# A change to a kernel

A Trainium2 kernel in raw Bass. Each change is traced through the code before it is run; then its result is given, and at the end why.

## The inputs

From the reference program:

~~~python
D_MODEL = 2048
BATCH = 1
SEQ = 256
DEPTH = 1
EPS = 1e-6
SSD_WIDTH = D_MODEL // 2
SSD_HEAD_DIM = 64
SSD_HEADS = SSD_WIDTH // SSD_HEAD_DIM
SSD_GROUPS = 2
SSD_STATE = 128
SSD_CONV = 4
SSD_CHUNK = 128
ATT_WIDTH = D_MODEL - SSD_WIDTH
ATT_HEAD_DIM = 128
ATT_HEADS = ATT_WIDTH // ATT_HEAD_DIM
ATT_KV_HEADS = 4
IDX_HEADS = 16
IDX_HEAD_DIM = 64
IDX_TOPK_MAX = 256
Q_BLOCK = 128
D_FF = 4 * D_MODEL
MIX_WIDTH = SSD_WIDTH + ATT_WIDTH
DT_COL_SCALE = 0.1
N_Z = SSD_WIDTH
N_BC = SSD_GROUPS * SSD_STATE
CONV_CH = SSD_WIDTH + 2 * N_BC
N_DT = SSD_HEADS
N_Q = ATT_HEADS * ATT_HEAD_DIM
N_KV = ATT_KV_HEADS * ATT_HEAD_DIM
N_QI = IDX_HEADS * IDX_HEAD_DIM
N_KI = IDX_HEAD_DIM
N_WI = IDX_HEADS
IN_SIZES = (N_Z, CONV_CH, N_DT, N_Q, N_KV, N_KV, N_QI, N_KI, N_WI)
IN_WIDTH = N_Z + CONV_CH + N_DT + N_Q + 2 * N_KV + N_QI + N_KI + N_WI
N_MIXERS = 4
FOX_HEADS = 16
FOX_HEAD_DIM = D_MODEL // FOX_HEADS
LRU_WIDTH = 2688
LRU_BLOCKS = 16
CONV_WIDTH = 4
LRU_C = 8.0
def setup_inputs(seed=0):
    out = dict(first_inputs(seed))
    for name, value in second_inputs(seed + 1).items():
        if name != "x":
            out[name + "_2"] = value
    return out
def setup_inputs(seed=0):
    import zlib
    import numpy as np
    out = dict(_drawn_inputs(seed))
    spreads = {}
    factors = {'conv_b': 6.945,
     'g_ssd': 12.521,
     'g_q': 8.0,
     'g_k': 8.0,
     'g_kidx': 4.6,
     'g_mlp': 3.274,
     'fox_b_f_2': 24.48,
     'norm_g_2': 8.0}
    for name, (base, spread) in spreads.items():
        noise = np.random.default_rng([zlib.crc32(name.encode()), seed]).standard_normal(out[name].shape)
        drawn = base * np.exp(spread * noise) if base else spread * noise
        out[name] = __import__('jax').numpy.asarray(drawn.astype(out[name].dtype))
    for name, factor in factors.items():
        out[name] = (out[name] * factor).astype(out[name].dtype)
    return out
~~~

## The kernel

This version passes the check below. Parts that the changes do not touch are left out, as marked.

~~~python
from contextlib import ExitStack
import concourse.bass as bass
from concourse import mybir
P = 128
TOK = 256
NT = TOK // P
D = 2048
KT = D // P
EPS = 1e-6
NEG = -1e30
SSD_W, HEADS_S, HD_S, GROUPS, STATE, TAPS = 1024, 16, 64, 2, 128, 4
HPG = HEADS_S // GROUPS
# ... lines 13 to 26 left out
W_SMALL = W_KW + HEADS_S
HEADS_F = 16
# ... lines 29 to 31 left out
DOWN = D // 512
HT = HALF // P
# ... lines 34 to 39 left out
UNITS = (3, 6, 8, 11, 14)
# ... lines 41 to 46 left out
AX = mybir.AxisListType.X
SCALE = HD ** -0.5
PARAMS = TAPS * 12 + 14
def hybrid_then_fox(nc, x, g_mix, w_in, conv_w, conv_b, dt_bias, a_log, d_skip, g_ssd, g_q, g_k,
# ... lines 51 to 53 left out
    with ctx:
        def sem(name):
            return ctx.enter_context(nc.semaphore(name))
        def sb(name, shape, dt=F32):
            return ctx.enter_context(nc.sbuf_tensor(name, shape, dt))
        ident = sb("ident", [P, P])
        junk = sb("junk", [P, 512], BF16)
        ssq = sb("ssq", [P, NT, 4])
        gT = sb("gT", [P, 4 * KT])
        rstd = sb("rstd", [P, 6, NT])
        def lined_up(at):
            return -(-at // LINE) * LINE
        arena = lined_up(nc.sbuf_base)
        def region(start, *layers):
            end = start
            for layer in layers:
                at = start
                for name, shape, dt in layer:
                    T[name] = nc.alloc_sbuf_tensor_at(name, shape, dt, offset=at)
                    size = 2 if dt == BF16 else 4
                    for n in shape[1:]:
                        size *= n
                    at += -(-size // 32) * 32
                end = max(end, at)
            assert end <= nc.sbuf_usable_end
            return end
        T = {}
        def combinations(start, at, n):
            low = region(start, [("CH" + at, [P, n, 4, P], F32R)])
# ... lines 83 to 94 stand in the diff
        at = region(arena, [("SM", [P, NT, W_SMALL], F32), ("VB", [P, 3 * HEADS_S + HD_I], F32),
                            ("PR", [PARAMS + 3 * KT, P], F32), ("PC", [P, PARAMS], F32),
# ... lines 97 to 104 left out
        low = region(at, [("NHm", [P, KT, W_SMALL], F32R)])
        region(low, [("NRm", [P, KT, W_SMALL], F32)], [("NLm", [P, KT, W_SMALL], F32R)])
        at = region(at3, [("RCm", [P, TOK], F32), ("SMT", [W_SMALL, TOK], F32)], [("XDD", [P, SSD_W], F32)],
                    [("ST", [P, GROUPS, 512], F32)])
        at = region(at, [("U", [P, CONV_CH // P, TAPS - 1 + TOK], F32)],
                    [("Q", [P, NT, HEADS_A * HD], F32), ("K", [P, NT, KV_A * HD], F32)],
                    [("Z", [P, NT, SSD_W], F32)])
        at = region(at, [("QI", [P, HEADS_I // 2, TOK], F32), ("R", [P, 2, 512], F32)],
                    [("QT", [P, HEADS_A, TOK], F32), ("KTt", [P, KV_A, TOK], F32)])
        at = region(at, [("KI2", [P, NT, 2 * HD_I], F32), ("KIT", [P, TOK], F32), ("SC", [P, 3 * P], F32),
                         ("WK", [P, TOK], F32), ("GT", [P, TOK], F32), ("EQ", [P, TOK], F32),
                         ("CS", [P, TOK], F32), ("M8", [P, 8], F32)],
                    [("Lm", [P, 4, 3 * P], F32), ("V", [P, NT, KV_A * HD], F32)])
        combinations(arena, "b", 4)
        at = region(arena, [("HB", [P, NT, D], F32)], [("FQ", [P, HEADS_F, TOK], F32)])
        low = region(at, [("hh", [P, HT, TOK], F32R), ("hl", [P, HT, TOK], F32R), ("RB", [P, 2, 512], F32)])
        combinations(low, "g", 1)
        region(at, [("G1", [P, D], F32)])
        at = region(at, [("FK", [P, HEADS_F, TOK], F32)])
        low = region(at, [("NHf", [P, KT, HEADS_F], F32R)])
        region(low, [("NRf", [P, KT, HEADS_F], F32)], [("NLf", [P, KT, HEADS_F], F32R)])
        low = region(at, [("FV", [P, NT, D], F32), ("PTf", [P, HEADS_F, 3 * P], F32)])
# ... lines 127 to 137 left out
        HB, FQ, hh, hl, RB, FK, G1, FV, PTf = (T[n] for n in "HB FQ hh hl RB FK G1 FV PTf".split())
# ... lines 139 to 141 left out
        FST, G = T["FST"], T["G"]
# ... lines 143 to 145 left out
        bank = [ctx.enter_context(nc.psum_tensor(f"bank{i}", [P, 512], F32)) for i in range(8)]
        acc = [[bank[0], bank[1]], [bank[2], bank[3]]]
# ... lines 148 to 151 left out
        chunk_used = sem("chunk_used")
        acc_freed = [[sem(f"acc_freed{p}{b}") for b in range(2)] for p in range(2)]
# ... lines 154 to 174 left out
        mixed_part = sem("mixed_part")
        mixed_sums = sem("mixed_sums")
        mixed_high = sem("mixed_high")
# ... lines 178 to 183 left out
        sum_ready = sem("sum_ready")
        ssq_ready = sem("ssq_ready")
        var_ready = sem("var_ready")
# ... lines 187 to 189 left out
        piece_landed = [sem(f"piece_landed{k}") for k in range(KT)]
# ... lines 191 to 193 left out
        xh_ready = sem("xh_ready")
# ... lines 195 to 201 left out
        tail_summed = sem("tail_summed")
        tail_squared = sem("tail_squared")
# ... lines 204 to 209 stand in the diff
            "oh_ready", "fqk_part", "fqk_ready", "conv_start", "conv_done", "silu_done",
            "dt_a", "dt_b", "adt_ready", "decay_in", "m_ready",
# ... lines 212 to 218 left out
        FOX = [("fq", 0), ("fk", D)]
# ... lines 220 to 223 left out
        B_WIN, O_WIN = 0, 0
# ... lines 225 to 231 left out
        B_FOX, O_FOX = B_M1 + 2 * B_HALF, O_M1 + O_HALF + O_DOWN[1] + DOWN
        def fox_acc(n):
            return O_FOX + (2 * n - (1 if n else 0) if n <= 8 else 7 + n)
        B_FOUT, O_FOUT = B_FOX + len(FOX), fox_acc(len(FOX))
        B_M2, O_M2 = B_FOUT + DOWN, O_FOUT + DOWN
# ... lines 237 to 242 left out
        PHASES = {b: (1, 1) for b in narrow_chunks}
        PHASES.update((b, (3, 0)) for b in wide_chunks)
# ... lines 245 to 250 left out
        def slot(buffer, b, j):
            high, low = PHASES.get((b, j), PHASES.get(b, (0, 0)))
# ... lines 253 to 307 left out
        def after_slot(b, s):
            return 4 * b + s + 1
        def score_heads(g):
# ... lines 311 to 317 stand in the diff
        def wait_full(eng, name):
            b, n = uses[name]
# ... lines 320 to 323 left out
        def wait_free(eng, name):
            b, n = uses[name]
            if n:
                eng.wait_ge(side_free[b], n)
        def full(ins, name):
            ins.then_inc(side_full[uses[name][0]], 1)
# ... lines 330 to 338 left out
        def _(sp):
# ... lines 340 to 392 left out
            def x_part(i, c0, width):
                cols = slice(c0, c0 + width)
# ... lines 395 to 423 left out
            for t in range(NT):
                for q in range(4):
                    cols = slice(512 * q, 512 * q + 512)
# ... lines 427 to 431 left out
        def split(b, j):
            return 4 * b + j - 3
# ... lines 434 to 493 left out
        def _(act):
            order = [0]
            def after(ins):
                order[0] += 1
                ins.then_inc(act_order, 1)
                act.wait_ge(act_order, order[0])
            def hi(b, j):
                act.wait_ge(raw_landed[j], landed(b, j))
                act.activation(slot(wh, b, j), slot(raw, b, j), ACT.Copy).then_inc(hi_ready, 1)
            def std(name_in, n_in, name_out, dst, src):
                act.wait_ge(name_in, n_in)
                act.activation(dst, src, ACT.Sqrt).then_inc(name_out, 1)
            def take_quarter(m, q):
                if m == 1:
                    act.wait_ge(chunk_used, 4 * (B_WOUT + DOWN - 1) + q + 1)
                for n in (2 * q, 2 * q + 1):
                    take_pair(m, n)
            def take_pair(m, n):
                wait_full(act, ("xt", m, n))
                for i in range(2):
# ... lines 514 to 519 stand in the diff
            def late_norm(m, b):
                hi(b, 0)
                if m == 1:
                    take_quarter(m, 2)
                hi(b, 1)
                squares(m - 1, 3)
                hi(b, 2)
                take_quarter(m, 3)
            def square_sums(which, q, src):
                act.wait_ge(ssq_ready, 4 * which + q + 1)
                after(act.activation(junk[:, :], src[0], ACT.Square, accum_out=ssq[:, 0, q:q + 1]))
                act.activation(junk[:, :], src[1], ACT.Square, accum_out=ssq[:, 1, q:q + 1]).then_inc(ssq_ready, 1)
            def squares(which, q):
                if which == 2:
                    act.wait_ge(chunk_used, 4 * (B_FOUT + q) + 4)
                    square_sums(which, q, [acc[(O_FOUT + q) % 2][t][:, :] for t in range(NT)])
                else:
                    act.wait_ge(sum_ready, 4 * (which - which // 3) + q + 1)
                    src = HB if which == 4 else X
                    square_sums(which, q, [src[:, t, 512 * q:512 * q + 512] for t in range(NT)])
# ... lines 540 to 549 left out
            def take(kind, o, n, b):
# ... lines 551 to 569 left out
                act.activation(dst, src[0:dst.shape[0], 0:dst.shape[1]], ACT.Copy, scale=rows_root)\
                   .then_inc(acc_freed[o % 2][1], 1)
            def mlp(b0, o0, u0, which):
                m = 3 if which == 4 else 1
                def pair_slot(b, s):
                    if s in UNITS:
                        i = unit(m, UNITS.index(s))
# ... lines 577 to 583 stand in the diff
                    act.wait_ge(chunk_used, 4 * b + 4)
                    for k in range(2):
                        act.wait_ge(hl_ready, 2 * u + k + 1)
                        act.activation(RB[:, k, :], acc[o % 2][k][:, :], ACT.Relu).then_inc(acc_freed[o % 2][k], 1)
                def part(u, o, b, j):
                    act.wait_ge(chunk_used, 4 * b + j + 1)
                    for k in range(2):
                        act.wait_ge(hl_ready, 2 * u + k + 1)
                        act.activation(RB[:, k, TOK:], acc[o % 2][k][:, TOK:], ACT.Copy).then_inc(part_ready, 1)
# ... lines 593 to 599 left out
                def hidden(j, half, n, b):
                    if j >= 2:
                        if half == 0 and n == 0:
                            return
                        u, e, wide, tile = up_acc(half, n), 1, False, 4 * n
                    else:
# ... lines 606 to 608 left out
                        u, e, wide, tile = up_acc(half, n + 1) - 1, 3, half == 0 and n == 0, 4 * n + 2
                        if wide:
                            tile = 4 * n
# ... lines 612 to 631 stand in the diff
                        od = o0 + O_HALF + O_DOWN[1]
                        for s in range(SLOTS):
# ... lines 634 to 636 left out
                        hi(b + UP + 4, 0)
                        act.wait_ge(chunk_used, after_slot(b + UP, UNITS[-1]))
                        act.activation(RB[:, 0, :], acc[od % 2][0][:, :], ACT.Copy)\
                           .then_inc(acc_freed[od % 2][0], 1)
# ... lines 641 to 662 left out
            def first_squares(q):
                act.wait_ge(x_landed[2 * q], 16)
                act.wait_ge(x_landed[2 * q + 1], 16)
                for t in range(NT):
                    ins = act.activation(junk[:, :], X[:, t, 512 * q:512 * q + 512], ACT.Square,
                                         accum_out=ssq[:, t, q:q + 1])
                    if t < NT - 1 or q < 3:
                        after(ins)
                if q == 3:
                    ins.then_inc(ssq_ready, 1)
            act.dma_start(GR[:, :], g_mix[0].rearrange("(k p) -> k p", p=P)).then_inc(gmix_landed, 16)
            wait_full(act, "gmix")
            free(act.activation(gT[:, 0:KT], side_bank("gmix")[:, 0:KT], ACT.Copy), "gmix")
            wait_emptied(act, "gmix")
            for n in range(8):
                if n == 0:
                    piece(0)
                take_pair(0, n)
# ... lines 681 to 688 stand in the diff
                act.activation(T[:, 2, :], T[:, 1, :], ACT.Exp).then_inc(told, 1)
                act.wait_ge(asked, 2)
                act.activation(T[:, 4, :], T[:, 3, :], ACT.Ln).then_inc(told, 1)
            def narrow_hi(m):
                h, came, l = narrow[m]
                act.wait_ge(narrow_landed, 48 if m else 32)
                act.activation(h[:, :, :], came[:, :, :], ACT.Copy).then_inc(narrow_high, 1)
# ... lines 696 to 727 left out
            def gated_squares(g):
                act.wait_ge(step["y_ready"], g + 1)
                for t in range(NT):
                    act.activation(junk[:, :], Y[:, t, 512 * g:512 * g + 512], ACT.Square,
                                   accum_out=SQS[:, 56 + 2 * t + g:57 + 2 * t + g]).then_inc(step["yss_ready"], 1)
# ... lines 733 to 908 left out
            for n in range(DOWN):
                for j in range(4):
                    if n or j >= 2:
                        hi(B_FOUT + n, j)
# ... lines 913 to 915 left out
                        fox_high(j + 4)
                    if n and j == 1:
# ... lines 918 to 930 stand in the diff
                act.wait_ge(tail_summed, t + 1)
                act.activation(junk[:, :], HB[:, t, 1536:], ACT.Square, accum_out=ssq[:, t, 3:4])\
# ... lines 933 to 935 left out
                act.activation(rstd[:, 5, t:t + 1], rstd[:, 5, t:t + 1], ACT.Sqrt).then_inc(tail_root, 1)
        @block.vector
        def _(dve):
            order = [0]
            def after(ins):
                order[0] += 1
                ins.then_inc(dve_order, 1)
                dve.wait_ge(dve_order, order[0])
            def lo(b, j):
                dve.wait_ge(hi_ready, split(b, j))
                dve.tensor_tensor(slot(wl, b, j), slot(raw, b, j), slot(wh, b, j).bitcast(F32), ALU.subtract)\
                   .then_inc(lo_ready, 1)
            def low_xt(name, n, sem_n):
                dve.wait_ge(xh_ready, sem_n)
                bk = side_bank(name)[:, :]
                dst = slice(2 * n, 2 * n + 2)
                ins = dve.tensor_tensor(XL[:, dst, :], bk.rearrange("p (k t) -> p k t", k=2),
                                        XH[:, dst, :].bitcast(F32), ALU.subtract)
                free(ins, name)
            def mean_square(m, n_ssq):
                dve.wait_ge(ssq_ready, n_ssq)
                after(dve.tensor_reduce(rstd[:, m, :], ssq[:, :, :], AX, ALU.add))
                return dve.tensor_scalar(rstd[:, m, :], rstd[:, m, :], 1.0 / D, EPS, ALU.mult, ALU.add)
            def inverse_square(m, n_ssq):
                after(mean_square(m, n_ssq))
                after(dve.reciprocal(rstd[:, m, :], rstd[:, m, :]))
            def inverse_root(m, n):
                dve.wait_ge(std_ready, n)
# ... lines 964 to 977 stand in the diff
                    low_pair(m, n)
            def late_norm(m, b, o):
                lo(b, 0)
                if m == 1:
                    low_quarter(m, 2)
                add_panel(o, b - 1, 3, X, rstd[:, 1, :] if m == 2 else None)
# ... lines 984 to 1004 left out
            def add_panel(o, b, q, dst, scale=None, first=False):
                dve.wait_ge(chunk_used, 4 * b + 4)
                cols = slice(512 * q, 512 * q + 512)
                for t in range(NT):
# ... lines 1009 to 1011 left out
                    elif scale is not None:
                        ins = dve.scalar_tensor_tensor(out=dst[:, t, cols], in0=src, scalar=scale[:, t:t + 1],
                                                       in1=dst[:, t, cols], op0=ALU.mult, op1=ALU.add)
                    else:
                        ins = dve.tensor_tensor(dst[:, t, cols], src, dst[:, t, cols], ALU.add)
# ... lines 1017 to 1047 left out
            def attn_logits(a, h, L, M, st):
# ... lines 1049 to 1054 left out
                bk, s0 = side_bank(("S", a, h)), 4 * (h % 4)
# ... lines 1056 to 1070 left out
            def attn_low(h):
                dve.wait_ge(step["oh_ready"], h + 1)
                ins = dve.tensor_tensor(XL[:, 8 + h, :], side_bank(("O", 0, h))[:, 0:TOK],
                                        XH[:, 8 + h, :].bitcast(F32), ALU.subtract)
                free(ins, ("O", 0, h))
            def mlp(b0, o0, u0, dst, m):
# ... lines 1077 to 1093 left out
                def low(u, tile, wide):
# ... lines 1095 to 1100 left out
                def hidden(j, half, n):
                    if j >= 2:
                        if half == 0 and n == 0:
                            return
                        u, wide, tile = up_acc(half, n), False, 4 * n
                    else:
# ... lines 1107 to 1109 left out
                        u, wide = up_acc(half, n + 1) - 1, half == 0 and n == 0
# ... lines 1111 to 1123 left out
                def combos_sums(i, u):
# ... lines 1125 to 1135 left out
                    dve.tensor_tensor(cs[:, 3, :], a12, cs[:, 1, :], ALU.subtract).then_inc(comb_sums, 1)
                def combos_low(i):
                    cs, ch, cl = combos(m, i)
                    dve.wait_ge(comb_high, unit(m, i) + 1)
                    dve.tensor_tensor(cl, cs, ch.bitcast(F32), ALU.subtract).then_inc(comb_low, 1)
                def pair_slot(b, s):
                    j = s % 4
                    if s not in UNITS:
                        lo(b + s // 4, j)
                        return
                    i = UNITS.index(s)
# ... lines 1147 to 1163 stand in the diff
                    return dve.scalar_tensor_tensor(out=d, in0=src, scalar=scale[:, t:t + 1], in1=d,
                                                    op0=ALU.mult, op1=ALU.add)
                def products(b, o):
                    r0, r1 = RB[:, 0, :], RB[:, 1, :]
                    q6, q7, p5 = acc[o % 2][1], acc[(o + 1) % 2][0], acc[(o + 1) % 2][1]
                    c = 6 * (m // 3)
                    dve.wait_ge(chunk_used, after_slot(b, UNITS[-1]))
                    dve.wait_ge(acc_freed[o % 2][0], o // 2 + 1)
                    dve.tensor_tensor(r1, q6[:, :], r0, ALU.subtract).then_inc(acc_freed[o % 2][1], 1)
                    add(0, 0, r0).then_inc(pair_part, 1)
                    dve.wait_ge(acc_freed[o % 2][1], o // 2 + 1)
                    dve.wait_ge(pair_part, c + 1)
                    dve.tensor_tensor(r0, r1, p5[:, :], ALU.subtract).then_inc(pair_part, 1)
# ... lines 1177 to 1184 left out
                def direct(b):
                    c = 6 * (m // 3)
                    dve.wait_ge(chunk_used, 4 * (b + 4))
                    dve.wait_ge(pair_part, c + 4)
                    dve.tensor_tensor(RB[:, 0, :], side[2][:, :], RB[:, 1, :], ALU.subtract).then_inc(pair_part, 1)
# ... lines 1190 to 1195 left out
                    for q in range(2):
                        dve.engine_nop().then_inc(sum_ready, 1)
                for half in range(2):
# ... lines 1199 to 1205 stand in the diff
                        for s in range(SLOTS):
                            pair_slot(b + UP, s)
                            if s < 2:
                                hidden(s, half, UP)
                            if s == (UNITS[0] + 1):
                                combos_low(NU - 1)
                        lo(b + UP + 4, 0)
# ... lines 1213 to 1276 left out
            def step_sizes():
                T = DTS
# ... lines 1279 to 1290 left out
            def score_add(g):
                t, per, hs = score_heads(g)
                wait_emptied(dve, ("score", g))
                for i in range(per):
# ... lines 1295 to 1298 left out
                    else:
                        ins = dve.scalar_tensor_tensor(out=SC[:, ctr(t)], in0=src, scalar=w, in1=SC[:, ctr(t)],
# ... lines 1301 to 1345 left out
            def conv_rest(i):
                dve.wait_ge(step["conv_start"], i + 1)
                for j in range(1, TAPS):
                    ins = dve.scalar_tensor_tensor(out=XC[:, i, :], in0=U[:, i, j:j + TOK],
# ... lines 1350 to 1407 left out
            def gated(g):
                cols = slice(512 * g, 512 * g + 512)
# ... lines 1410 to 1414 left out
            def gated_norm(g):
                for t in range(NT):
                    cols = slice(512 * g, 512 * g + 512)
# ... lines 1418 to 1485 left out
            def fox_logs():
                narrow_rows(2)
                dve.wait_ge(fb_landed, 16)
                T = FS
# ... lines 1490 to 1543 left out
            for n in range(8):
                for i in range(2):
                    k = 2 * n + i
                    dve.wait_ge(xh_ready, n + 1)
                    ins = dve.scalar_tensor_tensor(out=XL[:, k, :],
                                                   in0=side_bank(("xt", 0, n))[:, i * TOK:(i + 1) * TOK],
                                                   scalar=gT[:, k:k + 1], in1=XH[:, k, :].bitcast(F32),
                                                   op0=ALU.mult, op1=ALU.subtract)
                    if i == 0:
                        ins.then_inc(opening_low, 1)
                    else:
# ... lines 1555 to 1560 stand in the diff
                for j in range(4):
                    ahead(lo, B_WIN, 4 * n + j + 1)
                    if prev and j == (1 if prev[0] == "z" else 0):
                        take(*prev)
                    mix_side(4 * n + j)
                prev = (kind, O_WIN + n, seen.get(kind, 0), B_WIN + n)
# ... lines 1567 to 1599 left out
            for n, (kind, col) in enumerate(FOX):
                for j in range(4):
                    ahead(lo, B_FOX, 4 * n + j + 1)
# ... lines 1603 to 1605 left out
                    if j == 0 and prev and not 2 <= n <= 8:
                        take(*prev)
                prev = (kind, fox_acc(n), seen.get(kind, 0), B_FOX + n)
# ... lines 1609 to 1629 stand in the diff
                cols = slice(512 * q, 512 * q + 512)
                for t in range(NT):
                    ins = dve.tensor_tensor(HB[:, t, cols], HB[:, t, cols], G[:, cols], ALU.mult)
# ... lines 1633 to 1635 left out
            lo(B_FOUT, 1)
            for n in range(2, 6):
                fox_low(n)
            for n in range(DOWN):
                for j in range(4):
                    if n or j >= 2:
                        lo(B_FOUT + n, j)
                    if n == 0 and j >= 2:
                        fox_low(j + 4)
# ... lines 1645 to 1663 stand in the diff
            tail = slice(1536, 2048)
            for t in range(NT):
                if t == 0:
                    dve.wait_ge(first_tokens, 1)
                else:
                    dve.wait_ge(chunk_used, 4 * B_END)
                dve.scalar_tensor_tensor(out=HB[:, t, tail], in0=acc[o % 2][t][:, :], scalar=rstd[:, 3, t:t + 1],
                                         in1=HB[:, t, tail], op0=ALU.mult, op1=ALU.add).then_inc(tail_summed, 1)
                mine = rstd[:, 5, t:t + 1]
                dve.wait_ge(ssq_ready, 20)
                dve.wait_ge(tail_squared, t + 1)
                after(dve.tensor_reduce(mine, ssq[:, t, :], AX, ALU.add))
                dve.tensor_scalar(mine, mine, 1.0 / D, EPS, ALU.mult, ALU.add).then_inc(tail_mean, 1)
# ... lines 1677 to 1684 left out
                for q in range(4):
                    cols = slice(512 * q, 512 * q + 512)
# ... lines 1687 to 1689 left out
        def _(pe):
            def acc_wait(o, n=None):
                n = o // 2 if n is None else n
                if not (isinstance(n, int) and n == 0):
                    for t in range(2):
                        pe.wait_ge(acc_freed[o % 2][t], n)
            def rows(b, j, o_par, first, last, k0, h=XH, l=XL, tokens=range(NT), used=chunk_used):
                pe.wait_ge(lo_ready, split(b, j))
                for kk in range(4):
                    for t in tokens:
                        o = acc[o_par][t][:, :]
                        sh, sl = (z[:, k0 + kk, t * P:(t + 1) * P] for z in (h, l))
                        mh, ml = (slot(z, b, j)[:, kk, :] for z in (wh, wl))
                        pe.matmul(o, sh, mh, start=first and kk == 0, stop=False)
                        pe.matmul(o, sh, ml, start=False, stop=False)
                        mm = pe.matmul(o, sl, mh, start=False, stop=last and kk == 3)
                if used is not None:
                    mm.then_inc(used, 1)
            def cols(b, j, o_par, first, last, k0):
# ... lines 1709 to 1712 left out
            def half_cols(b, o):
                for j in range(4):
# ... lines 1715 to 1718 left out
                    for kk in range(8):
                        k = 8 * e + kk
                        at = 256 * (kk % 2)
                        for f in range(2):
                            bk = acc[x % 2][f]
# ... lines 1724 to 1739 left out
            def warm(n, bk=acc[1][1]):
                for i in range(n):
                    pe.transpose(bk[:, 0:P], ident[:, :], ident[:, :])
            def turn_first(n):
                pe.wait_ge(x_landed[n], 16)
                turn_pair(0, n)
            def opening_panel():
# ... lines 1747 to 1750 left out
                warm(6)
                for k in range(KT):
                    if k % 2:
                        wait_emptied(pe, ("xt", 0, k // 2))
                    else:
                        pe.wait_ge(opening_low, k // 2 + 1)
                    pe.wait_ge(piece_low, k + 1)
# ... lines 1758 to 1765 stand in the diff
                    turn_pair(m, n)
            def turn_pair(m, n):
                wait_free(pe, ("xt", m, n))
                bk = side_bank(("xt", m, n))
                for i in range(4):
                    k, t = 2 * n + i // 2, i % 2
                    mm = pe.transpose(bk[:, i * P:(i + 1) * P], X[:, t, k * P:(k + 1) * P], ident[:, :])
                full(mm, ("xt", m, n))
            def first_panel(form, m, b, o, plan={}):
                for j in range(4):
                    if j == 0:
                        acc_wait(o)
                    wait_emptied(pe, ("xt", m, 2 * j))
                    wait_emptied(pe, ("xt", m, 2 * j + 1))
                    form(b, j, o % 2, j == 0, j == 3, 4 * j)
                    if j == 1:
# ... lines 1782 to 1792 stand in the diff
                    mm = k_tile(b, k // 4, k % 4, o % 2, k == 0, k == KT - 1, k)
                    if k % 4 == 3:
                        mm.then_inc(chunk_used, 1)
                    if k % 4 == 1 and k < 12:
                        turn_quarter(m, k // 4 + 1)
            def panel(form, b, o, plan={}, slot=0):
                acc_wait(o)
# ... lines 1800 to 1809 left out
            def eight(b, s):
                j = s % 4
                pe.wait_ge(lo_ready, split(b + s // 4, j))
                for k in range(2):
                    for t in range(NT):
                        a = [z[:, 2 * s + k, t * P:(t + 1) * P] for z in (hh, hl)]
                        for c in range(2):
                            mm = three(side[2 * t + c], a, [slot(z, b + s // 4, j)[:, 2 * k + c, :] for z in (wh, wl)],
                                       s == 0 and k == 0, s == SLOTS - 1 and k == 1)
                mm.then_inc(chunk_used, 1)
            def seven(m, b, s, o):
                j, i = s % 4, UNITS.index(s)
# ... lines 1822 to 1828 stand in the diff
                p1, q6, q7, p5 = acc[o % 2][0], acc[o % 2][1], acc[(o + 1) % 2][0], acc[(o + 1) % 2][1]
                pe.wait_ge(lo_ready, split(b + s // 4, j))
# ... lines 1831 to 1838 left out
                three(side[2], a22, t4).then_inc(chunk_used, 1)
# ... lines 1840 to 1876 left out
            def attn_scores(a, h):
                bk = side_bank(("S", a, h))
# ... lines 1879 to 1883 left out
            def attn_turn(a, h, L):
                pe.wait_ge(step["probs_ready"], a * HEADS_A + h + 1)
                bk = side_bank(("PT", a, h))
# ... lines 1887 to 1889 left out
            def attn_values(a, h, PT):
# ... lines 1891 to 1895 left out
                bk = side_bank(("O", a, h))
# ... lines 1897 to 1914 left out
            def fill(name):
                wait_free(pe, name)
                bk = side_bank(name)
# ... lines 1918 to 2053 left out
            for n, (kind, col) in enumerate(FOX):
# ... lines 2055 to 2057 left out
                elif n:
                    panel(rows, B_FOX + n, fox_acc(n), FOX_AT, 4 * n)
            acc_wait(O_FOUT)
            for j in range(4):
                pe.wait_ge(step["fl_ready"], 2 * j + 2)
# ... lines 2063 to 2070 stand in the diff
        'fox_w_out_2']
def kernel(**inputs):
    import numpy as np
# ... lines 2074 to 2085 left out
~~~

## The check

Each version is built for the chip and then run in the instruction-level simulator with its race detector on. The run must end, and the outputs must be finite and agree with the reference within bounds. A version can fail by a data race, a semaphore race, a deadlock, NaN or inf, wrong values, a read of memory that it has not written, or a refusal by the build. The simulator fills memory that was never written with NaN and refuses most reads of bytes that still belong to an earlier tile.

## Change 1, to the kernel above

~~~diff
--- before.py
+++ after.py
@@ -83,12 +83,15 @@
             return region(low, [("CS" + at, [P, n, 4, P], F32)], [("CL" + at, [P, n, 4, P], F32R)])
         combinations(arena, "x", 4)
         arena = region(arena, [("X", [P, NT, D], F32)])
-        low = region(arena, [("TH", [P, 3, 512], F32R)])
-        region(region(low, [("TS", [P, 3, 512], F32)], [("TL", [P, 3, 512], F32R)]), [("G", [P, D], F32)])
+        def mixtures(start, at):
+            low = region(start, [("TH" + at, [P, 3, 512], F32R)])
+            return region(low, [("TS" + at, [P, 3, 512], F32)], [("TL" + at, [P, 3, 512], F32R)])
+        mixtures(region(mixtures(arena, "0"), [("G", [P, D], F32)]), "1")
         arena = region(arena, [("XHL", [P, KT, 2, TOK], F32R)])
         slots = [P, 3 * SLOT + 4 * 512 + (TURNS - 1) * ASIDE]
         arena = lined_up(region(arena, [("wh", slots, F32R)]))
-        X, XHL, TH, TS, TL, wh = (T[n] for n in "X XHL TH TS TL wh".split())
+        X, XHL, wh = T["X"], T["XHL"], T["wh"]
+        TH, TS, TL = ([T[n + at] for at in "01"] for n in ("TH", "TS", "TL"))
         XH, XL = XHL[:, :, 0, :], XHL[:, :, 1, :]
         arena = lined_up(region(arena, [("raw", slots, F32)], [("wl", slots, F32R)]))
         raw, wl = T["raw"], T["wl"]
@@ -204,6 +207,14 @@
         tail_mean = sem("tail_mean")
         tail_root = sem("tail_root")
         tail_inverse = sem("tail_inverse")
+        norm_tokens = sem("norm_tokens")
+        norm_squared = sem("norm_squared")
+        norm_mean = sem("norm_mean")
+        norm_root = sem("norm_root")
+        norm_inverse = sem("norm_inverse")
+        norm_summed = sem("norm_summed")
+        norm_high = sem("norm_high")
+        norm_low = sem("norm_low")
         step = {n: sem(n) for n in (
             "ki_var", "ki_std", "ki_rows", "scores_used",
             "qk_var", "qk_std", "qk_normed", "logits_ready", "exp_ready", "probs_ready",
@@ -311,7 +322,7 @@
             t, per, n = (0, 4, g) if g < 4 else (1, 2, g - 4)
             return t, per, [n % 2 + 2 * (per * (n // 2) + i) for i in range(per)]
         def ahead(part, b, n):
-            if n > (3 if b == 0 else 2):
+            if n > (4 if b == 0 else 2):
                 part(b + n // 4, n % 4)
         def side_bank(name):
             return side[uses[name][0]]
@@ -514,6 +525,8 @@
                     k = 2 * n + i
                     ins = act.activation(XH[:, k, :], side_bank(("xt", m, n))[:, i * TOK:(i + 1) * TOK], ACT.Copy,
                                          scale=gT[:, m * KT + k:m * KT + k + 1])
+                    if m == 3 and k == 0:
+                        ins.then_inc(norm_high, 1)
                 ins.then_inc(xh_ready, 1)
             def root(m, n):
                 std(var_ready, n, std_ready, rstd[:, m, :], rstd[:, m, :])
@@ -577,7 +590,8 @@
                         act.wait_ge(mixed_right, i + 1)
                         hi(b + s // 4, s % 4)
                         act.wait_ge(mixed_sums, i + 1)
-                        act.activation(TH[:, :, :], TS[:, :, :], ACT.Copy).then_inc(mixed_high, 1)
+                        at = UNITS.index(s) % 2
+                        act.activation(TH[at][:, :, :], TS[at][:, :, :], ACT.Copy).then_inc(mixed_high, 1)
                     else:
                         hi(b + s // 4, s % 4)
                 def whole(u, o, b):
@@ -612,20 +626,20 @@
                     o, u = o0 + half * O_HALF + u, u0 + half * U_HALF[0] + u
                     if j % 2:
                         high(u, tile, wide)
-                    elif wide:
-                        whole(u, o, b)
-                    else:
-                        part(u, o, b, e)
                         if half and tile // 2 - 1 in UNITS:
                             i = UNITS.index(tile // 2 - 1)
                             cs, ch, cl = combos(m, i)
                             act.wait_ge(comb_sums, unit(m, i) + 1)
                             act.activation(ch, cs, ACT.Copy).then_inc(comb_high, 1)
+                    elif wide:
+                        whole(u, o, b)
+                    else:
+                        part(u, o, b, e)
                 for half in range(2):
                     b = b0 + half * B_HALF
                     for n in range(UP):
                         for j in range(4):
-                            if n or j >= (2 if half else 3):
+                            if n or j >= (2 if half else 3 if which == 1 else 4):
                                 hi(b + n, j)
                             hidden(j, half, n, b + n)
                     if half:
@@ -681,8 +695,10 @@
                 if n:
                     piece(2 * n)
                 piece(2 * n + 1)
-                if n > 1 and n % 2 == 0:
+                if n in (2, 4):
                     first_squares(n // 2 - 1)
+            hi(B_WIN + 1, 0)
+            first_squares(2)
             first_squares(3)
             def dt_logs(T, asked, told):
                 act.wait_ge(asked, 1)
@@ -918,13 +934,21 @@
                         squares(2, n - 1)
             hi(B_M2, 0)
             act.activation(rstd[:, 5, :], rstd[:, 2, :], ACT.Sqrt)
-            squares(2, 3)
-            root(4, 3)
+            for t in range(NT):
+                if t == 0:
+                    act.wait_ge(norm_tokens, 1)
+                else:
+                    act.wait_ge(chunk_used, 4 * (B_FOUT + DOWN))
+                act.activation(junk[:, :], acc[(O_FOUT + 3) % 2][t][:, :], ACT.Square, accum_out=ssq[:, t, 3:4])\
+                   .then_inc(ssq_ready if t else norm_squared, 1)
+                act.wait_ge(norm_mean, t + 1)
+                act.activation(rstd[:, 4, t:t + 1], rstd[:, 4, t:t + 1], ACT.Sqrt).then_inc(norm_root, 1)
             take_quarter(3, 0)
             hi(B_M2, 1)
+            hi(B_M2, 2)
             take_quarter(3, 1)
+            hi(B_M2, 3)
             take_quarter(3, 2)
-            hi(B_M2, 2)
             take_quarter(3, 3)
             mlp(B_M2, O_M2, U_HALF[1], 4)
             for t in range(NT):
@@ -964,14 +988,19 @@
                 dve.reciprocal(rstd[:, m, :], rstd[:, m, :]).then_inc(step["rs_ready"], 1)
                 dve.wait_ge(step["rs_ready"], n)
             def low_pair(m, n):
-                dve.wait_ge(xh_ready, (0, 12, 20, 36)[m] + n + 1)
                 dve.wait_ge(gains_ready, 1)
                 for i in range(2):
                     k = 2 * n + i
+                    if m == 3 and k == 0:
+                        dve.wait_ge(norm_high, 1)
+                    else:
+                        dve.wait_ge(xh_ready, (0, 12, 20, 36)[m] + n + 1)
                     ins = dve.scalar_tensor_tensor(out=XL[:, k, :],
                                                    in0=side_bank(("xt", m, n))[:, i * TOK:(i + 1) * TOK],
                                                    scalar=gT[:, m * KT + k:m * KT + k + 1],
                                                    in1=XH[:, k, :].bitcast(F32), op0=ALU.mult, op1=ALU.subtract)
+                    if m == 3 and k == 0:
+                        ins.then_inc(norm_low, 1)
                 free(ins, ("xt", m, n))
             def low_quarter(m, q):
                 for n in (2 * q, 2 * q + 1):
@@ -1147,17 +1176,18 @@
                     n = unit(m, i)
                     w = [slot(raw, b + s // 4, j)[:, q, :] for q in range(4)]
                     dve.wait_ge(raw_landed[j], landed(b + s // 4, j))
-                    dve.wait_ge(chunk_used, after_slot(b, UNITS[i - 1]) if i else 4 * b)
-                    dve.tensor_tensor(TS[:, 0, :], w[0], w[1], ALU.add).then_inc(mixed_part, 1)
+                    th, ts, tl = (z[i % 2] for z in (TH, TS, TL))
+                    dve.wait_ge(chunk_used, after_slot(b, UNITS[i - 2]) if i > 1 else 4 * b)
+                    dve.tensor_tensor(ts[:, 0, :], w[0], w[1], ALU.add).then_inc(mixed_part, 1)
                     dve.tensor_tensor(w[1], w[1], w[3], ALU.add).then_inc(mixed_right, 1)
                     dve.wait_ge(mixed_part, 2 * n + 1)
-                    dve.tensor_tensor(TS[:, 1, :], TS[:, 0, :], w[3], ALU.add).then_inc(mixed_part, 1)
+                    dve.tensor_tensor(ts[:, 1, :], ts[:, 0, :], w[3], ALU.add).then_inc(mixed_part, 1)
                     dve.wait_ge(mixed_part, 2 * n + 2)
-                    dve.tensor_tensor(TS[:, 2, :], TS[:, 1, :], w[2], ALU.add).then_inc(mixed_sums, 1)
+                    dve.tensor_tensor(ts[:, 2, :], ts[:, 1, :], w[2], ALU.add).then_inc(mixed_sums, 1)
                     dve.wait_ge(mixed_sums, n + 1)
                     lo(b + s // 4, j)
                     dve.wait_ge(mixed_high, n + 1)
-                    dve.tensor_tensor(TL[:, :, :], TS[:, :, :], TH[:, :, :].bitcast(F32), ALU.subtract)\
+                    dve.tensor_tensor(tl[:, :, :], ts[:, :, :], th[:, :, :].bitcast(F32), ALU.subtract)\
                        .then_inc(mixed_low, 1)
                 def add(t, c, src):
                     d = dst[:, t, 512 * c:512 * c + 512]
@@ -1199,7 +1229,7 @@
                     b, od = b0 + half * B_HALF, o0 + half * O_HALF + O_DOWN[half]
                     for n in range(UP):
                         for j in range(4):
-                            if n or j >= (2 if half else 3):
+                            if n or j >= (2 if half else 3 if m == 1 else 4):
                                 lo(b + n, j)
                             hidden(j, half, n)
                     if half:
@@ -1555,6 +1585,7 @@
                         free(ins, ("xt", 0, n))
                     if k:
                         piece(k)
+            lo(B_WIN + 1, 0)
             seen = {}
             prev = None
             for n, (kind, col) in enumerate(WIN):
@@ -1609,21 +1640,30 @@
                 seen[kind] = seen.get(kind, 0) + 1
             def fox_panel(q, tokens=range(NT)):
                 cols, o = slice(512 * q, 512 * q + 512), O_FOUT + q
-                dve.wait_ge(ssq_ready, 10 + q)
+                if q == 3 and 0 in tokens:
+                    dve.wait_ge(norm_squared, 1)
+                else:
+                    dve.wait_ge(ssq_ready, 10 + q)
                 if q == 0:
                     dve.wait_ge(g1_landed, 16)
                 for t in tokens:
                     dve.tensor_tensor(HB[:, t, cols], acc[o % 2][t][:, :], G1[:, cols], ALU.mult)\
                        .then_inc(acc_freed[o % 2][t], 1)
-            def fox_added(q):
+            def fox_added(q, t):
                 cols, o = slice(512 * q, 512 * q + 512), O_FOUT + q
-                for t in range(NT):
-                    dve.wait_ge(acc_freed[o % 2][t], o // 2 + 1)
-                for t in range(NT):
-                    ins = dve.scalar_tensor_tensor(out=X[:, t, cols], in0=HB[:, t, cols],
-                                                   scalar=rstd[:, 4, t:t + 1], in1=X[:, t, cols],
-                                                   op0=ALU.mult, op1=ALU.add)
-                ins.then_inc(sum_ready, 1)
+                dve.wait_ge(acc_freed[o % 2][t], o // 2 + 1)
+                dve.scalar_tensor_tensor(out=X[:, t, cols], in0=HB[:, t, cols], scalar=rstd[:, 4, t:t + 1],
+                                         in1=X[:, t, cols], op0=ALU.mult, op1=ALU.add)\
+                   .then_inc(sum_ready if t else norm_summed, 1)
+            def norm_factor(t):
+                mine = rstd[:, 4, t:t + 1]
+                dve.wait_ge(ssq_ready, 13 if t else 12)
+                dve.wait_ge(norm_squared, 1)
+                after(dve.tensor_reduce(mine, ssq[:, t, :], AX, ALU.add))
+                dve.tensor_scalar(mine, mine, 1.0 / D, EPS, ALU.mult, ALU.add).then_inc(norm_mean, 1)
+                dve.wait_ge(norm_root, t + 1)
+                dve.reciprocal(mine, mine).then_inc(norm_inverse, 1)
+                dve.wait_ge(norm_inverse, t + 1)
             def last_gain(q):
                 dve.wait_ge(ssq_ready, 18 + q)
                 dve.wait_ge(g_landed, 16)
@@ -1645,19 +1685,23 @@
                     if n and j == 1:
                         fox_panel(n - 1)
             lo(B_M2, 0)
-            mean_square(4, 13).then_inc(var_ready, 1)
-            inverse_root(4, 3)
-            fox_added(0)
+            norm_factor(0)
+            for q in range(3):
+                fox_added(q, 0)
             fox_panel(3, [0])
+            fox_added(3, 0)
+            norm_factor(1)
+            fox_added(0, 1)
+            fox_panel(3, [1])
             low_quarter(3, 0)
-            fox_added(1)
-            fox_panel(3, [1])
+            fox_added(1, 1)
             lo(B_M2, 1)
             low_quarter(3, 1)
-            fox_added(2)
-            fox_added(3)
+            fox_added(2, 1)
+            lo(B_M2, 2)
+            fox_added(3, 1)
             low_quarter(3, 2)
-            lo(B_M2, 2)
+            lo(B_M2, 3)
             low_quarter(3, 3)
             mlp(B_M2, O_M2, U_HALF[1], HB, 3)
             o = O_M2 + O_HALF + O_DOWN[1] + DOWN - 1
@@ -1758,8 +1802,10 @@
                     mm = k_tile(B_WIN, k // 4, k % 4, O_WIN % 2, k == 0, k == KT - 1, k)
                     if k % 4 == 3:
                         mm.then_inc(chunk_used, 1)
-                    if k == 0 or k % 2 and k < KT - 3:
+                    if k == 0 or k % 2 and k < KT - 5:
                         turn_first(k // 2 + (2 if k else 1))
+                    if k == KT - 7:
+                        turn_first(7)
             def turn_quarter(m, q):
                 pe.wait_ge(sum_ready, 4 * (m - 1) + q + 1)
                 for n in (2 * q, 2 * q + 1):
@@ -1782,11 +1828,26 @@
                         turn_quarter(m, 3)
                     side_work(plan, j)
             def normed_panel(m, b, o):
-                acc_wait(o)
-                warm(30, acc[o % 2][1])
-                turn_quarter(m, 0)
+                for t in range(NT):
+                    if t:
+                        acc_wait(o)
+                        warm(14, acc[o % 2][1])
+                        pe.wait_ge(sum_ready, 4 * (m - 1) + 1)
+                    else:
+                        pe.wait_ge(norm_summed, 1)
+                    for n in range(2):
+                        if t == 0:
+                            wait_free(pe, ("xt", m, n))
+                        bk = side_bank(("xt", m, n))
+                        for i in range(2):
+                            mm = pe.transpose(bk[:, (2 * i + t) * P:(2 * i + t + 1) * P],
+                                              X[:, t, (2 * n + i) * P:(2 * n + i + 1) * P], ident[:, :])
+                        if t:
+                            full(mm, ("xt", m, n))
                 for k in range(KT):
-                    if k % 2 == 0:
+                    if k == 0:
+                        pe.wait_ge(norm_low, 1)
+                    elif k == 1 or k % 2 == 0:
                         wait_emptied(pe, ("xt", m, k // 2))
                     if k % 4 == 0:
                         pe.wait_ge(lo_ready, split(b, k // 4))
@@ -1822,7 +1883,7 @@
                 cs, ch, cl = combos(m, i)
                 n, first, last = unit(m, i), i == 0, i == NU - 1
                 w11, w_right, w21, w22 = ([slot(z, b + s // 4, j)[:, q, :] for z in (wh, wl)] for q in range(4))
-                t1, t2, t4 = ([z[:, q, :] for z in (TH, TL)] for q in range(3))
+                t1, t2, t4 = ([z[i % 2][:, q, :] for z in (TH, TL)] for q in range(3))
                 s1, s2, s3, s4 = ([z[:, q, :] for z in (ch, cl)] for q in range(4))
                 a11, a12 = ([z[:, 2 * s + k, 0:P] for z in (hh, hl)] for k in range(2))
                 a22 = [z[:, 2 * s + 1, P:2 * P] for z in (hh, hl)]
@@ -2063,8 +2124,16 @@
                 rows(B_FOUT, j, O_FOUT % 2, j == 0, j == 3, 4 * j)
                 if j < 2:
                     side_work(FOX_AT, 48 + j)
-            for n in range(1, DOWN):
+            for n in range(1, DOWN - 1):
                 panel(rows, B_FOUT + n, O_FOUT + n)
+            n = DOWN - 1
+            acc_wait(O_FOUT + n)
+            for j in range(2):
+                rows(B_FOUT + n, j, (O_FOUT + n) % 2, j == 0, False, 4 * j)
+            for t in range(NT):
+                for j in (2, 3):
+                    rows(B_FOUT + n, j, (O_FOUT + n) % 2, False, j == 3, 4 * j, tokens=[t],
+                         used=chunk_used if t else norm_tokens if j == 3 else None)
             mlp(3, B_M2, O_M2, U_HALF[1])
 _INS = ['x', 'g_mix', 'w_in', 'conv_w', 'conv_b', 'dt_bias', 'a_log', 'd_skip', 'g_ssd', 'g_q', 'g_k', 'g_kidx',
         'w_out', 'g_mlp', 'w_up', 'w_down', 'norm_g_2', 'mlp_w1_2', 'mlp_w2_2', 'fox_w_in_2', 'fox_b_f_2',
~~~

### Trace

1. Hunks in order.
- Layout: TH, TS, TL become two sets, "0" before G and "1" after it, under XHL.
- Eight `norm_*` semaphores.
- `ahead` threshold for b == 0 goes from 3 to 4.
- ACT `take_pair`: `norm_high` on m=3, k=0.
- ACT `pair_slot`: `TH[at]`, `TS[at]`. The combos copy moves to the odd j, and `mlp` skips four `hi` calls instead of three for the second MLP.
- Opening: `hi(B_WIN + 1, 0)` before `first_squares(2)`.
- ACT `squares(2, 3)` and `root(4, 3)` become a loop per token tile.
- DVE: `low_pair`, `pair_slot`, `mlp`, `lo(B_WIN + 1, 0)`, `fox_panel`, `fox_added(q, t)`, `norm_factor`.
- PE: `turn_first` schedule, `normed_panel`, `seven`, last fox output panel by token.

2. Space. One set is TH 3*512*4 = 6144 bytes plus a shared TS/TL of 6144, or 12288. The total is 12288 + 8192 (G) + 12288 = 32768. XHL is 16*2*256*4 = 32768, so the sets fit exactly inside it. G stays at byte 12288; set 1 covers XHL k = 10 to 15.

3. Is XHL still read when set 1 is first written? Unit i=1 waits `chunk_used` at `4*b`, and `pair_slot(b + UP, s)` passes the chunk after the up panels, so all matmuls reading XH and XL have ended. For i=2, set 0 waits for `after_slot(b, UNITS[0])`, the last PE read of unit 0; i=3 and i=4 wait for units 1 and 2. ACT uses `UNITS.index(s) % 2`, DVE `z[i % 2]` with the same index, PE `z[i % 2]`. TL shares bytes with TS elementwise, ordered by `mixed_high`. The three engines choose matching buffers.

4. Opening counts. `split(1, 0)` = 4+0-3 = 1, so chunk 1, j=0 is the first `hi` and the first `lo`. `ahead` now rejects n ≤ 4 and starts at n=5, chunk 1, j=1, so nothing is skipped or repeated. ACT issues this `hi` after every piece and all eight `take_pair(0, n)`, so PE and DVE can finish the opening without ACT if the load waits for them. SP's lines are left out; the `hi` still waits on `raw_landed`.

5. Opening turns. Old: k=0 gives 1; k=1,3,...,11 give 2 to 7. New: k=1 to 9 give 2 to 6, and k=9 also gives 7. All pairs appear once, in order. `wait_free` for pair 7 needs only an earlier pair emptied by DVE, which needs no later PE turn.

6. Second MLP count. ACT issues `hi(B_M2, 0..3)` before `mlp`; DVE issues four `lo` calls. In `mlp`, half 0 starts at n=1 for which=4 and m=3. `hi_ready` and `lo_ready` stay in `split` order. The first MLP keeps 3, matching `late_norm`.

7. Last fox panel. PE does j=0,1 for both tiles (`chunk_used` +2), t=0 with j=2 unmarked and j=3 marking `norm_tokens`, then t=1 with +2. Total 4 as before, and each of the last slots is released only after t=1. Start comes only with j=0. ACT then reads bank t=0 while PE writes bank t=1, different banks.

8. Does ACT overwrite `junk` before `squares(2, 2)` ends? DVE `fox_panel(2)` waits `ssq_ready` 12, then issues `lo(B_FOUT+3, 2)` and `lo(B_FOUT+3, 3)`; PE needs those before `norm_tokens`. The chain orders it. Between t=0 and t=1, `norm_mean` 1 follows DVE's wait on `norm_squared`.

9. Norm counts. `ssq_ready` is 12, then t=1 makes 13. `norm_factor(0)` needs 12 and `norm_squared` 1; `norm_factor(1)` needs 13. `norm_mean`, `norm_root`, `norm_inverse` reach 1, then 2. `fox_panel(3, [0])` waits `norm_squared`; `[1]` waits 13. `fox_added(3, 0)` waits `acc_freed[...][0]` after that panel. The later count of `ssq_ready` is unchanged.

10. `normed_panel`, m=3. `norm_summed` 1 means X[:,0,0:512] is final; t=1 waits `sum_ready` 9, the first `fox_added(0, 1)`. Destinations (2*i+t)*P are 0, 256, then 128, 384, the old layout. `full` fires at t=1 only. `acc_wait` precedes `warm`. Quarters 1 to 3 need `sum_ready` 10, 11, 12, issued by DVE in order. DVE's `low_quarter(3, 0)` needs only quarter 0, so no circle is seen. The bank numbers in `uses` are left out.

11. k=0 handoff. ACT marks `norm_high` after k=0 and reads columns 256 to 511 of the same side bank for k=1. DVE wakes on `norm_high` and reads columns 0 to 255. Can both reads be live in one bank? Nothing orders them, so yes. The Trainium skill's PSUM page counts two engines reading one bank and quadrant at once as a collision on silicon, reads against reads included. The columns are disjoint and neither access writes. Whether the simulator reports two reads is not shown, so this stays open as a risk under B.

12. Other `norm_high` and `norm_low` effects: PE at k=0 needs `norm_low`, at k=1 `wait_emptied`. XH k=0 is ordered through DVE's wait; k=1 uses `xh_ready` 37. Values are right.

13. Combos copy. The even and odd j of a pair share u and tile, so the same units are copied, after `high`. A wide tile is 0, giving -1, not in UNITS. The last unit's tile 30 comes in `hidden(1, ..., UP)`, before DVE's `combos_low(NU - 1)` at s=4. The place of the other `combos_low` calls is left out.

14. Weighing. Counts, layout and transitive orders all agree. The riskiest new access is the k=0 read of step 11: its data order is closed by `dve.wait_ge(norm_high, 1)`, but its bank sharing is closed by no line. As no bytes are in dispute, a pass is slightly more likely, with B the main alternative.

Verdict before the run: it passes the check (chance of passing: 57 in 100).

### Result

The version failed with a data race.

~~~text
PsumBankConflict: PSUM bank conflict (core 0): DVE READ(bank4) and the earlier Activation READ(bank4) both use PSUM bank 4, partitions 0-31, and nothing orders them: the earlier instruction is Activation instruction #708 and engine DVE is only synchronized with Activation instructions through #707.
Prior Instruction I-2588 : ACT Activation out=[dt.float32r@XHL_60_set+512:[[8192, 128], [1, 256]]] in=[dt.float32@bank4_set+256:[[512, 128], [1, 256]], 0, dt.float32@gT_set+49:[[64, 128], [1, 1]], 0] func=ActivationFunctionType.Copy  update:S[xh_ready]++1
Current Instruction I-5436 : DVE TensorScalarPtr wait:S[norm_high]>=1 out=[dt.float32r@XHL_60_set+256:[[8192, 128], [1, 256]]] in=[dt.float32@bank4_set:[[512, 128], [1, 256]], dt.float32@gT_set+48:[[64, 128], [1, 1]], dt.float32@XHL_60_set:[[8192, 128], [1, 256]]] op0=AluOpType.mult reverse0=False op1=AluOpType.subtract reverse1=False apply_transpose=False is_tensor_scalar_addr=False is_scalar_tensor_tensor=True is_tensor_tensor_scan=False negate_second_output=False  update:S[norm_low]++1
~~~

## Trying a fix

Step 11 found this fault. Activation #708 (`I-2588`) is the k=1 copy from `bank4_set+256`; `I-5436` is DVE's k=0 subtraction from `bank4_set`, released by `norm_high` at #707. A repair must delay DVE until `xh_ready` 37, which the k=1 copy raises; `norm_low` can stay.

~~~diff
--- before.py
+++ after.py
@@ -214,5 +214,4 @@
         norm_inverse = sem("norm_inverse")
         norm_summed = sem("norm_summed")
-        norm_high = sem("norm_high")
         norm_low = sem("norm_low")
         step = {n: sem(n) for n in (
@@ -526,6 +525,4 @@
                     ins = act.activation(XH[:, k, :], side_bank(("xt", m, n))[:, i * TOK:(i + 1) * TOK], ACT.Copy,
                                          scale=gT[:, m * KT + k:m * KT + k + 1])
-                    if m == 3 and k == 0:
-                        ins.then_inc(norm_high, 1)
                 ins.then_inc(xh_ready, 1)
             def root(m, n):
@@ -992,8 +989,5 @@
                 for i in range(2):
                     k = 2 * n + i
-                    if m == 3 and k == 0:
-                        dve.wait_ge(norm_high, 1)
-                    else:
-                        dve.wait_ge(xh_ready, (0, 12, 20, 36)[m] + n + 1)
+                    dve.wait_ge(xh_ready, (0, 12, 20, 36)[m] + n + 1)
                     ins = dve.scalar_tensor_tensor(out=XL[:, k, :],
                                                    in0=side_bank(("xt", m, n))[:, i * TOK:(i + 1) * TOK],
~~~

DVE now starts either read of a turned pair only after both ACT copies have completed, so ACT and DVE cannot meet in bank 4. `norm_low` still releases the PE's k=0 matmuls before DVE's k=1 subtraction. `xh_ready` counts do not change, and ACT's copies need nothing from that subtraction, so no circle arises. The remaining risk is a second fault in the large change, chiefly in left-out lines such as SP's waits or the combos calls. Chance of passing: 80 in 100.

The patched version passed the check.

The run confirms that the `xh_ready` wait closes the bank conflict, and it shows no further fault; the patched version was not run on a chip. The patch cures the fault, with no more order than the bank rule asks. It gives up the overlap of DVE's k=0 read with ACT's k=1 copy, and `norm_high` with it. `norm_low` stays. The sentence before the patch that a repair "must delay DVE until `xh_ready` 37" is too strong. The bank rule asks only that the two reads be ordered, so ACT's k=1 copy could instead wait for `norm_low`, with `norm_high` kept; that version was not run.

## Why change 1 failed

The deciding rule is the one on the Trainium skill's PSUM page: two engines must not use one bank and 32-partition quadrant at the same time, reads against reads included.

Before the change, `low_pair` waited on `xh_ready` ahead of its loop. `take_pair` makes that increment on the pair's second activation, so both ACT reads had completed before DVE's first.

A chip would be exposed too: the page measured ScalarE-read with VectorE-read on one bank and quadrant as raising `PSUM_COLLISION`, and says that colliding readers mostly get wrong data. The overlap in this kernel was not run on a chip.

The trace in hindsight. Step 11 found the pair of reads and the page's rule, then left the case open with "Whether the simulator reports two reads is not shown". By the rule it had cited, two unordered reads of one bank were already a fault.

Step 14 went wrong in weighing: "As no bytes are in dispute, a pass is slightly more likely" measures by bytes, where the rule goes by bank and quadrant, so that disjoint columns do not help.

Step 12's "Values are right" holds only for the data order, since a collision can itself return wrong data. Recounted, the layout sum 32768, the turn counts, `ssq_ready` 12 and 13, `sum_ready` 9 and `xh_ready` 37 stand. The patched version keeps all of these and passes.

To carry over. When a change lets a second engine start on part of a PSUM bank earlier, check that every access the first engine still makes to that bank and quadrant is ordered with it, reads and disjoint columns included.
